# A change to a kernel

A Trainium2 kernel in raw Bass. Each change is traced through the code before it is run; then its result is given, and at the end why.

## The inputs

From the reference program:

~~~python
D_MODEL = 1024
BATCH = 1
SEQ = 2048
DEPTH = 1
DEC_BATCH = 1
DEC_SEQ = 32
PAST_LEN = 512
CHUNK = 64
WINDOW = 128
BAND_CHUNKS = WINDOW // CHUNK
CACHE_WIN = min(WINDOW, PAST_LEN)
HEAD_DIM = 64
N_Q_HEADS = 8
N_KV_HEADS = 2
GQA_GROUP = N_Q_HEADS // N_KV_HEADS
ATT_WIDTH = N_Q_HEADS * HEAD_DIM
KV_WIDTH = N_KV_HEADS * HEAD_DIM
ATT_SCALE = HEAD_DIM ** -0.5
RWKV_HEADS = 8
RWKV_HEAD = 64
RWKV_WIDTH = RWKV_HEADS * RWKV_HEAD
DECAY_LORA = 64
AAA_LORA = 64
GATE_LORA = 128
SHIFT_WIDTH = 3 * RWKV_WIDTH + DECAY_LORA + AAA_LORA + GATE_LORA
SHIFT_SPLITS = (RWKV_WIDTH, 2 * RWKV_WIDTH, 3 * RWKV_WIDTH,
                3 * RWKV_WIDTH + DECAY_LORA, 3 * RWKV_WIDTH + DECAY_LORA + AAA_LORA)
N_BRANCH = 2
GATE_WIDTH = N_BRANCH * D_MODEL
OFF_K = ATT_WIDTH
OFF_V = OFF_K + KV_WIDTH
OFF_RW = OFF_V + KV_WIDTH
OFF_GATE = OFF_RW + SHIFT_WIDTH
IN_WIDTH = OFF_GATE + GATE_WIDTH
D_FF = ((8 * D_MODEL + 3 * 256 - 1) // (3 * 256)) * 256
RMS_EPS = 1e-6
def setup_inputs(seed: int = 0) -> dict:
    key = jax.random.key(seed)
    ks = jax.random.split(key, 32)
    f32 = jnp.float32
    L = DEPTH
    nrm = lambda k, shape, scale: jax.random.normal(k, shape, f32) * scale
    return {
        'x_prompt': nrm(ks[0], (BATCH, SEQ, D_MODEL), 1.0),
        'x_sample': nrm(ks[1], (DEC_BATCH, DEC_SEQ, D_MODEL), 1.0),
        'cache_attn_k': nrm(ks[2], (L, DEC_BATCH, CACHE_WIN, N_KV_HEADS, HEAD_DIM), 1.0),
        'cache_attn_v': nrm(ks[3], (L, DEC_BATCH, CACHE_WIN, N_KV_HEADS, HEAD_DIM), 1.0),
        'state_rwkv': nrm(ks[4], (L, DEC_BATCH, RWKV_HEADS, RWKV_HEAD, RWKV_HEAD), 0.5),
        'state_shift': nrm(ks[5], (L, DEC_BATCH, 1, SHIFT_WIDTH), 1.0),
        'norm1_g': 1.0 + nrm(ks[6], (L, D_MODEL), 0.1),
        'w_in': nrm(ks[7], (L, D_MODEL, IN_WIDTH), D_MODEL ** -0.5),
        'attn_sinks': nrm(ks[8], (L, N_Q_HEADS), 1.0),
        'mu_shift': jax.random.uniform(ks[9], (L, SHIFT_WIDTH), f32),
        'w0': -1.0 + nrm(ks[10], (L, RWKV_WIDTH), 0.5),
        'w2': nrm(ks[11], (L, DECAY_LORA, RWKV_WIDTH), 0.5 * DECAY_LORA ** -0.5),
        'a0': nrm(ks[12], (L, RWKV_WIDTH), 0.1),
        'a2': nrm(ks[13], (L, AAA_LORA, RWKV_WIDTH), 0.5 * AAA_LORA ** -0.5),
        'g2': nrm(ks[14], (L, GATE_LORA, RWKV_WIDTH), GATE_LORA ** -0.5),
        'k_k': 1.0 + nrm(ks[15], (L, RWKV_WIDTH), 0.1),
        'k_a': 1.0 + nrm(ks[16], (L, RWKV_WIDTH), 0.1),
        'r_k': nrm(ks[17], (L, RWKV_HEADS, RWKV_HEAD), 0.1),
        'lnx_g': 1.0 + nrm(ks[18], (L, RWKV_WIDTH), 0.1),
        'lnx_b': nrm(ks[19], (L, RWKV_WIDTH), 0.02),
        'w_branch': nrm(ks[20], (L, N_BRANCH, ATT_WIDTH, D_MODEL), ATT_WIDTH ** -0.5),
        'w_out': nrm(ks[21], (L, D_MODEL, D_MODEL), D_MODEL ** -0.5),
        'norm2_g': 1.0 + nrm(ks[22], (L, D_MODEL), 0.1),
        'w_ffn_gate': nrm(ks[23], (L, D_MODEL, D_FF), D_MODEL ** -0.5),
        'w_ffn_up': nrm(ks[24], (L, D_MODEL, D_FF), D_MODEL ** -0.5),
        'w_ffn_down': nrm(ks[25], (L, D_FF, D_MODEL), D_FF ** -0.5),
        'final_norm_g': 1.0 + nrm(ks[26], (D_MODEL,), 0.1),
    }
def setup_inputs(seed=0):
    import zlib
    import numpy as np
    out = dict(_drawn_inputs(seed))
    spreads = {}
    factors = {'attn_sinks': 8.0, 'lnx_b': 8.0}
    for name, (base, spread) in spreads.items():
        noise = np.random.default_rng([zlib.crc32(name.encode()), seed]).standard_normal(out[name].shape)
        drawn = base * np.exp(spread * noise) if base else spread * noise
        out[name] = __import__('jax').numpy.asarray(drawn.astype(out[name].dtype))
    for name, factor in factors.items():
        out[name] = (out[name] * factor).astype(out[name].dtype)
    return out
~~~

## The kernel

This version passes the check below. Parts that the changes do not touch are left out, as marked.

~~~python
import itertools
from contextlib import ExitStack
import concourse.bass as bass
from concourse import mybir
F32 = mybir.dt.float32
F32R = mybir.dt.float32r
ALU = mybir.AluOpType
ACT = mybir.ActivationFunctionType
AX = mybir.AxisListType.X
D = 1024
CH = 64
NSAMP = 32
KD = D // 128
DFF = 2816
NFF = DFF // 128
GROUPS = (2, 4, 4, 4, 4, 4)
# ... lines 17 to 20 left out
BT = 512
NB = 4
MT = BT + NSAMP
HT = MT // 2
# ... lines 25 to 42 left out
M_ID, M_ONE, M_LM, M_YD, M_XD, M_HEAD, M_MEAN, NMAT = 0, 1, 2, 3, 4, 5, 6, 7
CV = CH + 1
NEG = -1e30
def width(b):
    return MT if b == NB - 1 else BT
def tokens(b):
    own = [(slice(0, BT), slice(CH + b * BT, CH + b * BT + BT))]
    return own + [(slice(BT, MT), slice(0, NSAMP))] if b == NB - 1 else own
# ... lines 51 to 57 left out
def group_unit(s):
    return U_FF + sum(2 * g + KD for g in GROUPS[:s])
NU = group_unit(len(GROUPS))
NRAW = 7
KEPT = ("G", "Fg", "Fu", "Fd")
def plane(s, k):
# ... lines 64 to 71 stand in the diff
        self.q = []
        self.h, self.cols = (2, HT) if width(b) > BT else (1, BT)
        self.half, self.spread = 0, self.h
    @property
    def last(self):
        return self.q[-1]
class Plan:
    def __init__(self):
        self.quanta, self.tiles, self.units, self.start, self.by = [], [], [], {}, {}
        self.slot, self.again, self.kept = [], [], {}
        self.product, self.made, self.where = {}, {}, {}
# ... lines 83 to 123 left out
        before = None
# ... lines 125 to 148 left out
        self.ring, self.before, latest = {}, {}, []
# ... lines 150 to 206 left out
    def first_of(self, j):
        return self.by["P0", NB - 1, j].q[0]
# ... lines 209 to 216 left out
    def ffn(self, b, open_end):
        self.begin("F", b)
        for s, g in enumerate(GROUPS):
            for j in range(g):
                if b == NB - 1 and sum(GROUPS[:s]) + j in SEVENS:
                    if j % 2 == 0:
                        self.seven(b, s, sum(GROUPS[:s]) + j)
                    continue
                at = [(what, b, sum(GROUPS[:s]) + j, group_unit(s) + 2 * j + i) for i, what in enumerate(("Fg", "Fu"))]
                if s == j == 0:
                    self.columns(*at)
                else:
                    for c in at:
                        self.column(*c)
                if s == 1 and j == 0:
                    self.down(b, 0)
            if b == NB - 1 and s == len(GROUPS) - 1:
                for f in range(2):
                    self.down(b, s, f)
            elif s and not (open_end and s == len(GROUPS) - 1):
                self.down(b, s)
    def down(self, b, s, half=None):
# ... lines 239 to 241 left out
        for first in range(0, KD, per):
# ... lines 243 to 246 left out
            source = [(group_unit(s) + 2 * g + first + d, g, 0) for d in range(per)]
# ... lines 248 to 302 left out
        self.sample, self.first = g == NB * NPAIR, g == 0
# ... lines 304 to 312 left out
        self.before = before
# ... lines 314 to 341 left out
        for p, after in zip(own, own[1:] + [None]):
# ... lines 343 to 361 left out
def run(*streams):
    heads = []
    for i, s in enumerate(streams):
        for tag in s:
            heads.append([tag, i, s])
            break
    while heads:
        head = min(heads, key=lambda x: x[0:2])
        for tag in head[2]:
            assert tag >= head[0], (tag, head[0])
            head[0] = tag
            break
        else:
            heads.remove(head)
# ... lines 376 to 381 left out
def hybrid_layer(nc, x, w, col, mats, loras, kv_cache, st_in, shift_in,
                 y, st_s, st_p, shift_s, shift_p, kv_s, kv_p):
    plan = Plan()
    pairs = pairs_of(plan)
    Q = plan.start
# ... lines 387 to 390 left out
    with ExitStack() as ctx:
        def sem(name):
            return ctx.enter_context(nc.semaphore(name))
# ... lines 394 to 426 left out
        xlast = place("xlast", [128, KD, MT], at_rw)
# ... lines 428 to 431 left out
        e1, acc, accn, rs = (new(n, [128, MT]) for n in ("e1", "acc", "accn", "rs"))
# ... lines 433 to 436 left out
        mat = new("mat", [128, M_HEAD, 128])
# ... lines 438 to 482 left out
        tph, tpl = ([place(f"{n}{i}", [128, 4, HT], at + 16 * HT * i, F32R) for i in range(4)]
                    for n, at in (("tph", at_m), ("tpl", at_m + KD * 4 * MT)))
        tpf = [place(f"tpf{i}", [128, HT], at_q + 4 * HT * i) for i in range(4)]
        sf = [place(f"sf{i}", [128, WP], at_rw + 8 * 4 * PW + 4 * WP * i) for i in range(4)]
        at_t = at_q + 16 * HT
        sl_at = [at_t + 4 * WP * i for i in range(5)] + [at_b + 8192, at_b + 8192 + 8 * MT, at_rw + 13 * 4 * PW]
        assert at_t + 20 * WP <= at_q + 4 * 4 * PW + 2 * 4 * KW and 4 * WP <= 4 * MT
# ... lines 490 to 492 left out
        up = place("up", [128, MT], at_b)
        p0, p2, u2, u3 = (place(n, [128, HT], at_b + 4 * MT + 4 * HT * i) for i, n in enumerate(("p0", "p2", "u2", "u3")))
        PS = ctx.enter_context(nc.psum_tensor("PS", [128, 8, 512], F32))
        ini, ld, cst_ld = sem("ini"), sem("ld"), sem("cst_ld")
        w_ld = [sem(f"w_ld{i}") for i in range(2)]
        kept_ld, kept_st = ([sem(f"{n}{i}") for i in range(4)] for n in ("kept_ld", "kept_st"))
        hi_done, lo_done = sem("hi_done"), sem("lo_done")
        dense = sem("dense_quanta")
        evac = {"V": sem("dve_evac"), "A": sem("act_evac")}
        xs_a, fix, lmu, lor, gp1, lead_kv = (sem(n) for n in ("xs_act", "xs_first", "lead_mu", "lora_in", "gate_in", "lead_kv"))
# ... lines 503 to 509 stand in the diff
        f_e, f_acc, f_hi, f_lo = sem("f_e"), sem("f_acc"), sem("f_hi"), sem("f_lo")
        f_t = sem("f_tanh")
        h_t, h_hi, h_lo = sem("h_t"), sem("h_hi"), sem("h_lo")
        raw_hi, raw_lo, raw_p, f_s, f_v = sem("raw_hi"), sem("raw_lo"), sem("raw_p"), sem("f_scaled"), sem("f_prod")
        n1_sq, n1_add, n1_ms, n1_rs = sem("n1_sq"), sem("n1_add"), sem("n1_ms"), sem("n1_rs")
        n2_sq, n2_add, n2_ms, n2_rs = sem("n2_sq"), sem("n2_add"), sem("n2_ms"), sem("n2_rs")
        V, A, G, Tn = sem("dve_front"), sem("act_front"), sem("pool_front"), sem("pe_front")
        V2, A2, G2, T2 = sem("dve_tail"), sem("act_tail"), sem("pool_tail"), sem("pe_tail")
        head_in = sem("head_in")
        aside_ld = [sem(f"aside_ld{i}") for i in range(4)]
        t_f, t_hi, t_lo = sem("t_sum"), sem("t_hi"), sem("t_lo")
        s_ld = [sem(f"s_ld{u}") for u in range(4)]
        s_made = [sem(f"s_made{u}") for u in range(4)]
        s_hi, s_lo, p_v, p_r = sem("s_hi"), sem("s_lo"), sem("p_sum"), sem("p_scaled")
        stp_out, st_ld, s_out = sem("stp_out"), sem("st_ld"), sem("s_out")
# ... lines 525 to 568 left out
        SUMS = [("X", 1), ("X", 2), ("N", 0), ("F", 0), ("N", 1), ("F", 1), ("N", 2), ("F", 2), ("F0", 3), ("F1", 3)]
        raw_out = [e1, acc]
        ring = [t[:] for t in (e1, acc, accn)] + [xin[:, 4 + i, :] for i in range(4)]
        rings = {"X": ring[0:2] + ring[3:7], "N": ring}
        def rate(what, b):
            return accn if (what, b) == ("X", 2) else rs
        def written_as(what, b):
            return KD * (X_FOR[b] if what == "X" else N2[b])
        def group_of(j):
            return sum(1 for g in itertools.accumulate(GROUPS) if g <= j)
        def act_plane(j):
            s = group_of(j)
            return plane(s, j - sum(GROUPS[:s]))
        def made_before(j, u):
            n = SEVENS.index(j)
            h = next(h for h, made in plan.made.items() if made == (SEVENS[n - 2], u))
# ... lines 585 to 591 stand in the diff
            return sum(1 for i in range(j + 1) if i not in SEVENS)
# ... lines 593 to 603 stand in the diff
            return Q["late", 0] + 36.0 + 12.0 * k + 2.5 * i
        def share(what, b):
            return slice(HT * int(what[1]), HT * int(what[1]) + HT) if what[1:] else slice(0, width(b))
        def final(what, b, k):
            return tile("Fd" + what[1:], b, (len(GROUPS) - 1) * KD + k)
        def mf(b):
            return SUMS.index(("F", b))
        def xs_count(b, i):
            return b * 2 * NRW + (3 if b == NB - 1 else 2) * (i + 1)
        def free_h(n1, b, k):
            if n1:
                if b == 0:
                    return 0
                return tile("Fu", b - 2, NFF - 1).last - KD + min(k + 1 if b >= NB - 1 else k, KD - 1) + 2
            return Q["F", b] - 2 * KD + 2 * k + 2
        def free_x(b, k):
            return Q["G", b] - 2 * KD + 2 * k + 2
# ... lines 621 to 631 left out
        def n2_tag(m, k, part):
            what, b = SUMS[m]
            if what == "X":
                z = Q["A", 0] + (62, 106)[m]
                if part in ("t", "hi", "lo"):
                    z = Q["G", b]
                    return z + {"t": -100.0 + 13.0 * k if k < 6 else -23.9 + 2 * k, "hi": -13.7 + 2 * k, "lo": -12.4 + 2 * k}[part]
                return z + {"ld": -22 + 2.5 * k, "sq": 5 * k, "add": 1.3 + 5 * k, "ms": 39.5, "ln": 41.0, "ex": 42.2}[part]
            if what == "N":
                if part in ("sq", "add"):
                    return tile("W", b, k).last + {"sq": 2.4, "add": 3.7}[part]
                if part in ("ms", "ln", "ex"):
                    return Q["A", b + 1] + {"ms": 4.5, "ln": 6.0, "ex": 7.2}[part]
                z = Q["F", b]
                return z + {"t": -26.0 + 1.3 * k if k < 7 else -11.9, "hi": -13.7 + 2 * k, "lo": -12.4 + 2 * k}[part]
            if part in ("sq", "add"):
                return final(what, b, k).last + {"sq": 2.2, "add": 3.5}[part]
            end = final(what, b, KD - 1).last
            return end + {"ms": 4.9, "ln": 6.2, "ex": 7.4, "t": 10.0 + 3 * k}[part]
        @block.sync
        def _(sp):
            def weights():
                for r, u in enumerate(plan.fresh):
# ... lines 655 to 657 left out
                    at = 0
                    for n, planes_, skip in plan.units[u]:
                        cols = slice(128 * at, 128 * (at + planes_))
                        sp.dma_start(raw[r % 2][:, cols], w[n, :, 128 * skip:128 * (skip + planes_)]).then_inc(w_ld[r % 2], 16)
                        at += planes_
# ... lines 663 to 672 stand in the diff
            def kept_aside():
                for h, i in plan.aside.items():
                    yield plan.first_of(SEVENS[-1]) + 28.4 + i
                    c, cols = kept_cols(h)
                    g = written[c, h % 2]
                    sp.wait_ge(dense, plan.first_of(SEVENS[-1]))
                    sp.wait_ge(kept_st[g % 4], piece_stores[g])
                    sp.dma_start(sh[0][i][:].bitcast(F32), kept_h[:, c, cols]).then_inc(aside_ld[i], 16)
                    sp.dma_start(sl[0][i][:].bitcast(F32), kept_l[:, c, cols]).then_inc(aside_ld[i], 16)
# ... lines 682 to 686 left out
            def keep():
                for h in piece_stores:
                    yield plan.rounded(h) + 3.0
                    c, cols = kept_cols(h)
                    sp.wait_ge(hi_done, plan.split(h) + 1)
                    sp.dma_start(kept_h[:, c, cols], wh[h % 4][:].bitcast(F32)).then_inc(kept_st[h % 4], 16)
                    sp.wait_ge(lo_done, plan.split(h) + 1)
                    sp.dma_start(kept_l[:, c, cols], wl[h % 4][:].bitcast(F32)).then_inc(kept_st[h % 4], 16)
            def kept_again():
                for h in piece_loads:
                    last, i = plan.before[h], plan.ring[h]
                    yield plan.piece[last][-1] + 1.2
                    c, cols = kept_cols(h)
# ... lines 700 to 704 left out
                    sp.dma_start(wh[i][:].bitcast(F32), kept_h[:, c, cols]).then_inc(kept_ld[i], 16)
                    sp.dma_start(wl[i][:].bitcast(F32), kept_l[:, c, cols]).then_inc(kept_ld[i], 16)
            def x_in():
                for n, b in enumerate((1, 2, 1, 2, 3)):
                    for k in range(KD):
                        if n == 0:
                            yield n2_tag(0, k, "ld")
                        elif n == 1:
                            yield n2_tag(0, k, "sq") + 2.0
                            sp.wait_ge(n2_sq, k + 1)
# ... lines 715 to 717 left out
                        else:
                            yield n1_tag(b, k, "ld")
                            if k == 0:
                                sp.wait_ge(dense, Q["B", b - 1])
                        into = xres_ if n < 3 else xin
                        for own, there in tokens(b):
                            sp.dma_start(into[:, k, own], x[:, k, there]).then_inc(xin_ld[k], 16)
            def x_res():
                for b in range(NB):
                    for k in range(KD):
# ... lines 728 to 730 left out
                        elif b < NB - 1:
                            yield n2_tag(mf(b - 1), k, "t") + 16.0
                            sp.wait_ge(y_st[k], 16 * b)
                        else:
                            yield Q["W", b] + 0.4 + 0.8 * k
                            if k == 0:
                                sp.wait_ge(dense, Q["W", b])
                        for own, there in tokens(b):
                            sp.dma_start(xres[b][:, k, own], x[:, k, there]).then_inc(xres_ld[k], 16)
# ... lines 740 to 746 left out
            def gates_in():
                for b in range(NB):
                    T = width(b)
                    for d, k in itertools.product(range(KD), range(2)):
                        if d < 2:
                            yield Q["B", b] + 0.1 + 0.2 * d + 0.1 * k
# ... lines 753 to 760 left out
                        sp.wait_ge(g_st[d], 32 * (GATE_TURN.index(b) + 1))
                        buf = (gb3 if b == NB - 1 else gb)[d % 2]
                        sp.dma_start(buf[:, k, 0:T], scr[b % 3][:, k * KD + d, 0:T]).then_inc(g_ld[d % 2][k], 16)
            def y_out():
                for b in range(NB - 1):
                    for k in range(KD):
                        yield n2_tag(mf(b), k, "t") + 1.0
                        sp.wait_ge(y_done, b * KD + k + 1)
# ... lines 769 to 780 stand in the diff
                for k in range(KD):
                    yield -99.0 + 0.5 * k
                    sp.dma_start(xin[:, k, 0:BT], x[:, k, CH:CH + BT]).then_inc(xin_ld[k], 16)
                yield -93.0
                sp.dma_start(mat[:], mats[:, 0:M_HEAD]).then_inc(ld, 16)
                sp.dma_start(q[:, 0, 0:128], mats[:, M_HEAD]).then_inc(ld, 16)
                cols = slice(C_SINK, C_SINK + 4)
                sp.dma_start(sinks[:, 0, :], col[:, cols]).then_inc(ld, 16)
                for par in range(2):
                    sp.dma_start(sinks[half_rows(1 - par), 1, :], col[half_rows(par), cols]).then_inc(ld, 16)
# ... lines 791 to 793 left out
                sp.dma_start(kv_s[:, :, 0:128 - NSAMP], kv_cache[:, :, NSAMP:128]).then_inc(s_out, 16)
# ... lines 795 to 798 left out
                sp.dma_start(kv_s[:, :, 128 - NSAMP:128], kvp[:, :, KS + CH:KS + CH + NSAMP]).then_inc(s_out, 16)
# ... lines 800 to 808 left out
                sp.dma_start(st[:, :, 0:CH], st_in).then_inc(st_ld, 16)
                p = pairs[-1]
                yield p.t("VAR", 0.5)
                sp.wait_ge(V2, p.at("V2", "so"))
                sp.dma_start(st_s, st[:, :, 0:CH]).then_inc(s_out, 16)
# ... lines 814 to 820 stand in the diff
                for n, (t, p, k) in enumerate(plan.quanta):
                    yield float(n)
                    piece, first = 2 * (n // KD) + p // 4, n == t.q[0]
                    if n == plan.piece[piece][0]:
                        if piece in plan.made:
# ... lines 826 to 838 left out
                    if n in plan.product:
# ... lines 840 to 869 left out
                    else:
# ... lines 871 to 873 left out
                        if t.stage != "Fd1" and n < tile(t.stage, b, s * KD).q[0] + KD:
                            pe.wait_ge(f_lo, NFF * b + sum(GROUPS[:s]) + k + 1)
                    cols = slice(128 * (p % 4), 128 * (p % 4) + 128)
# ... lines 877 to 883 left out
            def part_product(n, t, p, k, piece, first):
                j, m = plan.product[n]
                if j == SEVENS[0] and m in (2, 3, 5, 6):
                    pe.wait_ge(t_lo, 4 * k + 4)
# ... lines 888 to 895 left out
                cols = slice(128 * (p % 4), 128 * (p % 4) + 128)
# ... lines 897 to 900 left out
            def norm_sum(b, s, one):
                if b < NB - 1:
                    return pe.matmul(PS[:, one, 0:BT], mat[:, M_ONE], s[:, 0:BT], start=True, stop=True)
                for f in range(2):
                    mm = pe.matmul(PS[:, 6 + f, 0:HT], mat[:, M_ONE], s[:, f * HT:f * HT + HT], start=True, stop=True)
                return mm
            def norms1():
                for u, b in enumerate(USES):
                    yield n1_tag(b, 0, "ms")
                    if b == 0:
                        pe.wait_ge(ld, LDALL)
                    pe.wait_ge(n1_sq, KD * u + 1)
                    pe.wait_ge(n1_add, (KD - 1) * (u + 1))
                    if b == NB - 1:
                        pe.wait_ge(n2_rs, 2 * (mf(b - 2) + 1))
                    norm_sum(min(b, NB - 1), nsum, 6).then_inc(n1_ms, 1)
# ... lines 917 to 922 stand in the diff
                        pe.wait_ge(n2_rs, 1)
                    if what[0] == "F" and b >= NB - 2:
                        pe.wait_ge(n1_rs, 2 * len(USES))
                    if what[1:]:
                        pe.matmul(PS[:, 6 + int(what[1]), 0:HT], mat[:, M_ONE], accn[:, share(what, b)],
                                  start=True, stop=True).then_inc(n2_ms, 1)
                    else:
                        norm_sum(b, accn, 7).then_inc(n2_ms, 1)
# ... lines 931 to 949 left out
            def fronts():
                for pr in pairs:
                    yield from front(pr)
            def tails():
                for pr in pairs:
                    yield from tail(pr)
# ... lines 956 to 1232 left out
        def _(act):
# ... lines 1234 to 1242 left out
            def rounding():
                for h in (2 * u + i for u in plan.fresh for i in range(2)):
                    yield plan.rounded(h)
                    r, u = plan.split(h) // 2, h // 2
                    act.wait_ge(w_ld[r % 2], unit_loads[u])
                    if h >= 4:
                        act.wait_ge(dense, plan.piece[h - 4][-1] + 1)
                    if plan.is_kept(h - 4):
                        act.wait_ge(kept_st[h % 4], piece_stores[h - 4])
                    src = raw[r % 2][:, WP * (h % 2):WP * (h % 2) + WP]
                    act.activation(wh[h % 4][:], src, ACT.Copy).then_inc(hi_done, 1)
            def shifted():
                for b in range(NB):
                    for i in range(NRW):
# ... lines 1257 to 1270 left out
                        if b == NB - 1:
                            act.activation(shs[:, i:i + 1], PS[:, bank(t) + 1, HT - 1:HT], ACT.Copy).then_inc(xs_a, 1)
# ... lines 1273 to 1279 left out
            def gate_tanh():
                for n, b in enumerate(GATE_TURN):
                    for i in range(2 * KD):
                        t = tile("G", b, i)
                        yield t.last + 1.05
                        act.wait_ge(dense, t.last + 1)
                        if i >= 4:
                            act.wait_ge(g_st[(i - 4) % KD], 32 * n + 16 * ((i - 4) // KD + 1))
                        elif n in (1, 2):
                            act.wait_ge(g_st[i + 4], 32 * n)
                        tanh_table()
                        act.activation(view(gst[:, i % 4, 0:width(b)], b), psv(t), ACT.Tanh, scale=0.5).then_inc(evac["A"], 1)
            def merged():
                for b in range(NB):
                    T = width(b)
                    for d in range(KD):
                        yield tile("Br", b, d).last + 3.2
                        act.wait_ge(m_sum, b * KD + d + 1)
                        act.activation(mh[b][:, d, 0:T], acc[:, 0:T], ACT.Copy).then_inc(m_hi, 1)
            def ffn():
                for b in range(NB):
                    T = width(b)
                    for j in range(NFF):
# ... lines 1303 to 1307 left out
                        if j:
                            act.wait_ge(f_acc, b * NFF + j)
# ... lines 1310 to 1312 left out
                        if b == NB - 1:
                            act.wait_ge(f_s, whole(j))
                            act.activation(e2[:, 0:T], e1[:, 0:T], ACT.Tanh, scale=0.5).then_inc(f_t, 1)
                        else:
                            act.activation(view(e1[:, 0:T], b), psv(t), ACT.Tanh, scale=0.5).then_inc(f_t, 1)
                        yield tile("Fu", b, j).last + (3.4 if b == NB - 1 else 2.3)
                        act.wait_ge(f_acc, b * NFF + j + 1)
# ... lines 1320 to 1327 left out
            def sevens():
                for i, j in enumerate(SEVENS):
                    q0 = plan.first_of(j)
                    for what, after, out in (("P0", 4, p0), ("P2", 12, p2)):
                        t = tile(what, NB - 1, j)
                        yield q0 + after + 0.05
                        act.wait_ge(dense, q0 + after)
                        if i and what == "P0":
                            act.wait_ge(*freed(tile("P3", NB - 1, SEVENS[i - 1])))
                        elif i:
                            act.wait_ge(p_v, 2 * i)
                        act.activation(out[:], psv(t), ACT.Copy).then_inc(evac["A"], 1)
                    yield q0 + 23.8
                    act.wait_ge(p_r, 4 * i + 2)
                    act.wait_ge(f_v, j)
                    tanh_table()
                    act.activation(e2[:, 0:MT], e1[:, 0:MT], ACT.Tanh, scale=-0.5).then_inc(f_t, 1)
            def sevens_done():
                for j in SEVENS:
                    yield after(j, 33.4)
                    act.wait_ge(f_acc, (NB - 1) * NFF + j + 1)
                    act.activation(fh[NB - 1][:, act_plane(j), 0:MT], acc[:, 0:MT], ACT.Copy).then_inc(f_hi, 1)
            def sums_rounded():
                for n, j in enumerate(SEVENS):
                    for u in range(4):
                        yield sum_tag(j, u) + 2.6
                        if n == u == 0:
                            act.wait_ge(t_lo, 16)
                            act.wait_ge(n1_rs, 2 * len(USES))
                        if n == 1 and u == 0:
                            for k in range(KD):
                                act.wait_ge(y_st[k], 16 * (NB - 1))
                        if n >= 2:
                            act.wait_ge(dense, made_before(j, u) + 1)
                        act.wait_ge(s_ld[u], 16 * (n + 1))
                        act.activation(sh[n % 2][u][:], sf[u][:], ACT.Copy).then_inc(s_hi, 1)
            def halves():
                for k in range(4):
                    for i in range(4):
                        yield half_tag(k, i) + 1.6
                        act.wait_ge(t_f, 6 * k + (2, 3, 5, 6)[i])
                        if k == i == 0:
                            act.wait_ge(dense, Q["late", 0])
                        act.activation(tph[i][:, k, :], tpf[i][:], ACT.Copy).then_inc(t_hi, 1)
            def raw_first():
                for k in range(KD):
                    yield n1_tag(0, k, "rawhi")
                    act.wait_ge(xin_ld[k], loads(0))
                    act.activation(mh[0][:, k, :], xin[:, k, 0:BT], ACT.Copy, scale=cst[:, C_N1 + k:C_N1 + k + 1]).then_inc(raw_hi, 1)
            def norm1():
# ... lines 1378 to 1418 left out
            def norm2(which):
                sq = [acc, e1]
                for m in which:
                    what, b = SUMS[m]
                    own = share(what, b)
                    for k in range(KD):
                        yield n2_tag(m, k, "sq")
                        if what == "X":
                            act.wait_ge(xin_ld[k], X_LOADED[b])
                            if m and k == 0:
                                act.wait_ge(n2_ms, 1)
# ... lines 1430 to 1437 left out
                        if k == 1 and what[0] == "F":
                            act.wait_ge(f_lo, NFF * (b + 1))
                        if k == 1 and what == "N":
                            act.wait_ge(m_lo, KD * (b + 1))
                        if k >= 3:
                            act.wait_ge(n2_add, (KD - 1) * m + k - 2)
                        out = accn if k == 0 else sq[k % 2]
                        act.activation(out[:, own], xres[b][:, k, own], ACT.Square).then_inc(n2_sq, 1)
                    yield n2_tag(m, 0, "ln")
                    act.wait_ge(n2_ms, m + 1)
                    if what == "F":
                        act.wait_ge(h_t, KD * (N2[b] + 1))
                    done = sum(KD for w_, _ in SUMS[:m] if w_ == "F")
                    sum_ = PS[:, 6 + int(what[1]), 0:HT] if what[1:] else PS[:, 7, 0:BT]
                    if done:
                        act.wait_ge(y_done, done)
# ... lines 1454 to 1464 left out
            def fronts():
                for pr in pairs:
                    yield from front(pr)
            def tails():
                for pr in pairs:
                    yield from tail(pr)
# ... lines 1471 to 1556 left out
            def tail(pr):
# ... lines 1558 to 1580 left out
                log_table()
                go("v1", fl(oo), PS[:, 7, 0:4 * W], ACT.Ln, bias=bias[:, 1:2], scale=1.0 / 64)
                act.wait_ge(A2, pr.at("A2", "v1"))
                go("v2", fl(oo), fl(oo), ACT.Exp, scale=-0.5)
                yield pr.t("VAR", 1.95 if pr.closing else 2.95)
# ... lines 1586 to 1595 stand in the diff
                for b in range(NB):
                    yield Q["A", b] + 2.2
                    if b:
                        pool.wait_ge(xs_a, xs_count(b - 1, NRW - 1))
                        if b > 1:
# ... lines 1601 to 1603 left out
                        pool.tensor_copy(kvp[:, :, 0:CH], kvp[:, :, BT:BT + CH]).then_inc(lead_kv, 1)
                    if b == NB - 1:
                        pool.tensor_tensor(shmu[:], shin[:], cst[:, C_MU:C_MU + NRW], ALU.mult).then_inc(lmu, 1)
            def fronts():
                for pr in pairs:
                    yield from front(pr)
            def tails():
                for pr in pairs:
                    yield from tail(pr)
# ... lines 1613 to 1676 left out
                step.end()
            def halves_rest():
                for k in range(4):
                    for i in range(4):
                        yield half_tag(k, i) + 3.0
# ... lines 1682 to 1700 stand in the diff
                    else:
                        pool.dma_start(out, part).then_inc(s_made[u], 16)
            def scaled_sevens():
                for n, j in enumerate(SEVENS):
                    for what, out, cols, at in (("P1", e1, slice(0, HT), 10.2), ("P4", e1, slice(HT, MT), 21.5),
                                                (None, up, slice(HT, MT), 26.6), ("P6", up, slice(0, HT), 29.4)):
# ... lines 1707 to 1711 left out
                        pool.tensor_tensor(out[:, cols], out[:, cols], nrs[:, cols], ALU.mult).then_inc(p_r, 1)
            pool.wait_ge(ld, LDALL)
            run(leads(), fronts(), tails(), halves_rest(), weight_sums(), scaled_sevens())
        @block.vector
        def _(dve):
# ... lines 1717 to 1735 left out
            def ffn_rest():
                for b in range(NB):
                    T = width(b)
                    for j in range(NFF):
# ... lines 1740 to 1743 left out
                        dve.wait_ge(f_hi, b * NFF + j + 1)
# ... lines 1745 to 1763 left out
            def projections():
                for b in range(NB):
                    for i in range(NRW):
                        t = tile("A", b, i)
                        if b == 0 and i < NRAW:
# ... lines 1769 to 1772 left out
                            dve.tensor_tensor(out[:, 0:BT], psv(t), nrs[:, 0:BT], ALU.mult).then_inc(raw_p, 1)
# ... lines 1774 to 1776 left out
                            lerp(rw[:, i, 1:BT], out[:, 0:BT - 1], i).then_inc(evac["V"], 1)
# ... lines 1778 to 1781 left out
                        if t.h == 1:
                            lerp(rw[:, i, 1:BT], PS[:, k, 0:BT - 1], i).then_inc(evac["V"], 1)
                        else:
                            lerp(rw[:, i, 1:HT + 1], PS[:, k, 0:HT], i)
                            lerp(rw[:, i, HT + 1:BT], PS[:, k + 1, 0:BT - HT - 1], i)
                            lerp(rw[:, i, BT + 1:MT], PS[:, k + 1, BT - HT:HT - 1], i).then_inc(evac["V"], 1)
# ... lines 1788 to 1817 left out
            def merged():
# ... lines 1819 to 1859 left out
            def ffn():
# ... lines 1861 to 1925 left out
            def sevens_done():
                for i, j in enumerate(SEVENS):
                    n = (NB - 1) * NFF + j
                    yield after(j, 26.4)
                    dve.wait_ge(f_t, n + 1)
                    dve.scalar_tensor_tensor(out=e1[:, 0:MT], in0=e2[:, 0:MT], scalar=-1.0, in1=e1[:, 0:MT],
                                             op0=ALU.add, op1=ALU.mult).then_inc(f_v, 1)
                    yield after(j, 31.3)
                    dve.wait_ge(f_v, j + 1)
                    dve.wait_ge(p_r, 4 * i + 4)
                    dve.wait_ge(f_lo, n)
                    dve.tensor_tensor(acc[:, 0:MT], e1[:, 0:MT], up[:, 0:MT], ALU.mult).then_inc(f_acc, 1)
                    yield after(j, 35.2)
                    dve.wait_ge(f_hi, n + 1)
                    dve.tensor_tensor(fl[NB - 1][:, act_plane(j), 0:MT], acc[:, 0:MT], fh[NB - 1][:, act_plane(j), 0:MT],
                                      ALU.subtract).then_inc(f_lo, 1)
# ... lines 1942 to 1947 left out
            def halves():
                b = NB - 1
                for k in range(4):
# ... lines 1951 to 1953 left out
                    if k == 0:
# ... lines 1955 to 1958 left out
                        dve.wait_ge(dense, Q["late", 0])
                    else:
                        dve.wait_ge(t_lo, 4 * k)
                    x1, x2, z1, z2 = (xlast[:, d, c0:c0 + HT] for d in (k, k + 4) for c0 in (0, HT))
                    dve.tensor_tensor(tpf[0][:], x2, x1, ALU.subtract).then_inc(t_f, 1)
                    dve.wait_ge(t_f, 6 * k + 1)
                    dve.tensor_scalar(tpf[0][:], tpf[0][:], c(k), None, ALU.mult).then_inc(t_f, 1)
                    yield half_tag(k, 1)
                    dve.wait_ge(t_f, 6 * k + 2)
                    dve.scalar_tensor_tensor(out=tpf[1][:], in0=z2, scalar=c(k + 4), in1=tpf[0][:],
                                             op0=ALU.mult, op1=ALU.subtract).then_inc(t_f, 1)
                    yield half_tag(k, 2)
                    dve.tensor_scalar(tpf[2][:], x2, c(k), None, ALU.mult).then_inc(t_f, 1)
                    dve.wait_ge(t_f, 6 * k + 4)
                    dve.scalar_tensor_tensor(out=tpf[2][:], in0=z2, scalar=c(k + 4), in1=tpf[2][:],
                                             op0=ALU.mult, op1=ALU.subtract).then_inc(t_f, 1)
                    yield half_tag(k, 3)
                    dve.scalar_tensor_tensor(out=tpf[3][:], in0=z1, scalar=c(k + 4), in1=tpf[1][:],
                                             op0=ALU.mult, op1=ALU.subtract).then_inc(t_f, 1)
            def scaled_pair(b, j, T):
# ... lines 1979 to 1984 left out
                else:
                    dve.wait_ge(f_acc, b * NFF + j)
                dve.tensor_tensor(view(e1[:, 0:T], b), psv(t), r, ALU.mult).then_inc(evac["V"], 1)
# ... lines 1988 to 1990 left out
                dve.wait_ge(f_t, b * NFF + j + 1)
# ... lines 1992 to 1995 left out
                if j:
                    dve.wait_ge(f_lo, b * NFF + j)
# ... lines 1998 to 2000 left out
                dve.tensor_tensor(acc[:, 0:T], acc[:, 0:T], e1[:, 0:T], ALU.mult).then_inc(f_acc, 1)
            def raw_first():
                for k in range(KD):
                    yield n1_tag(0, k, "rawlo")
                    dve.wait_ge(raw_hi, k + 1)
                    raw_rest(ml[0][:, k, :], xin[:, k, 0:BT], C_N1 + k, mh[0][:, k, :]).then_inc(raw_lo, 1)
            def raw_rest(out, src, c, hi):
                return dve.scalar_tensor_tensor(out=out, in0=src, scalar=cst[:, c:c + 1], in1=hi, op0=ALU.mult, op1=ALU.subtract)
            def norm1():
                for u, b in enumerate(USES):
                    T = width(min(b, NB - 1))
                    if b == NB:
                        yield from last_raw(b, u, T)
                        continue
                    for k in range(1, KD):
                        yield n1_tag(b, k, "add")
                        if b == 0 and k == 1:
                            dve.wait_ge(ld, LDALL)
                        dve.wait_ge(n1_sq, KD * u + k + 1)
                        if k > 1:
                            dve.wait_ge(n1_add, (KD - 1) * u + k - 1)
                        dve.tensor_tensor(nsum[:, 0:T], nsum[:, 0:T], nt[k % 2][:, 0:T], ALU.add).then_inc(n1_add, 1)
                    for k in range(KD):
                        yield n1_tag(b, k, "t")
                        dve.wait_ge(n1_rs, 2 * (u + 1))
                        if k >= 2:
                            dve.wait_ge(h_lo, KD * N1[b] + k - 1)
                        scaled(nt[k % 2][:, 0:T], xin[:, k, 0:T], C_N1, k, nrs[:, 0:T]).then_inc(h_t, 1)
            def last_raw(b, u, T):
                for k in range(KD):
                    yield n1_tag(b, k, "rawlo")
                    dve.wait_ge(h_hi, KD * N2[NB - 1] + k + 1)
                    raw_rest(hl[NB - 1][:, k, 0:T], xlast[:, k, 0:T], C_N2 + k, hh[NB - 1][:, k, 0:T]).then_inc(h_lo, 1)
                    if k:
                        yield n1_tag(b, k, "add")
                        dve.wait_ge(n1_sq, KD * u + k + 1)
                        if k > 1:
                            dve.wait_ge(n1_add, (KD - 1) * u + k - 1)
                        dve.tensor_tensor(nsum[:, 0:T], nsum[:, 0:T], nt[k % 2][:, 0:T], ALU.add).then_inc(n1_add, 1)
            def norm2(which):
                sq = [acc, e1]
# ... lines 2042 to 2048 stand in the diff
                            dve.wait_ge(n2_add, (KD - 1) * m + k - 1)
                        dve.tensor_tensor(accn[:, own], accn[:, own], sq[k % 2][:, own], ALU.add).then_inc(n2_add, 1)
                    for k in range(KD):
                        yield n2_tag(m, k, "t")
                        dve.wait_ge(n2_rs, 2 * (m + 1))
                        xr = xres[b][:, k, own]
                        if what[0] == "F":
                            scaled(xr, xr, C_NF, k, rs[:, own]).then_inc(y_done, 1)
                            continue
                        buffers, gain = rings[what], C_N1 if what == "X" else C_N2
                        if k >= len(buffers):
                            dve.wait_ge(h_lo, written_as(what, b) + k - len(buffers) + 1)
                        if (what, b) == ("X", 1):
                            dve.wait_ge(xin_ld[k], 64)
                        scaled(buffers[k % len(buffers)][:, own], xr, gain, k, rate(what, b)[:, own]).then_inc(h_t, 1)
            def fronts():
                for pr in pairs:
                    yield from front(pr)
            def tails():
                for pr in pairs:
                    yield from tail(pr)
# ... lines 2070 to 2279 left out
            def tail(pr):
# ... lines 2281 to 2302 left out
                def output(c):
                    dve.wait_ge(T2, pr.at("T2", f"o2{c}"))
                    for par, name in enumerate(("E", "O")):
                        r, there = half_rows(par), half_rows(1 - par)
# ... lines 2307 to 2371 left out
def kernel(**inputs):
# ... lines 2373 to 2395 left out
    first = 0
# ... lines 2397 to 2406 left out
    def cols(v):
# ... lines 2408 to 2450 left out
~~~

## The check

Each version is built for the chip and then run in the instruction-level simulator with its race detector on. The run must end, and the outputs must be finite and agree with the reference within bounds. A version can fail by a data race, a semaphore race, a deadlock, NaN or inf, wrong values, a read of memory that it has not written, or a refusal by the build. The simulator fills memory that was never written with NaN and refuses most reads of bytes that still belong to an earlier tile.

## Change 1, to the kernel above

~~~diff
--- before.py
+++ after.py
@@ -64,8 +64,7 @@
     return k + 2 if s == 0 else k
 MADE = {2: 0, 3: 1, 4: 2, 5: 3}
 OWN_BANK = {"P0": (0, 0), "P1": (1, 1), "P2": (1, 0), "P3": (0, 1), "P4": (1, 0), "P5": (0, 0), "P6": (0, 1)}
-FIRST7 = 2
-SEVENS = [j for s in range(FIRST7, len(GROUPS)) for j in range(sum(GROUPS[:s]), sum(GROUPS[:s + 1]))]
+SEVENS = list(range(4, NFF))
 class Tile:
     def __init__(self, stage, b, i, n):
         self.stage, self.b, self.i, self.n = stage, b, i, n
@@ -503,7 +502,7 @@
         xin_ld = [sem(f"xin_ld{k}") for k in range(KD)]
         xres_ld = [sem(f"xres_ld{k}") for k in range(KD)]
         y_st = [sem(f"y_st{k}") for k in range(KD)]
-        y_done = sem("y_done")
+        y_done, ys_st = sem("y_done"), sem("ys_st")
         g_st = [sem(f"g_st{k}") for k in range(KD)]
         g_ld = [[sem(f"g_ld{i}_{k}") for k in range(2)] for i in range(2)]
         m_sum, m_hi, m_lo = sem("m_sum"), sem("m_hi"), sem("m_lo")
@@ -585,7 +584,7 @@
             return plan.piece[h][-1] if n >= 2 else None
         def sum_tag(j, u):
             n = SEVENS.index(j)
-            if n % 4 < 2:
+            if n < 2 or plan.first_of(SEVENS[n - n % 2]) > plan.first_of(SEVENS[n - 1 - n % 2]) + 28:
                 return plan.first_of(SEVENS[n - n % 2]) - (58.0, 28.0)[n % 2] + 5.0 * u
             return plan.first_of(SEVENS[n - 2]) + 13.0 + 4.5 * u
         def whole(j):
@@ -593,11 +592,11 @@
         def after(j, at):
             q0 = plan.first_of(j)
             return q0 + (at if at < 28 or q0 + 28 in plan.product else 28 + (at - 28) / 2)
-        SUM_GROUPS = list(range(FIRST7, len(GROUPS)))
+        SUM_RUNS = [(s, list(js)) for s, js in itertools.groupby(SEVENS, group_of)]
         SUM_STEPS = ((0, (1, 0)), (3, (0, 0)), (0, (1, 1)), (3, (1, 0)), (1, 0), (1, (0, 0)), (2, 1), (2, (0, 1)))
         def sums_tag(i):
-            b, i = divmod(i, 4 * len(SUM_GROUPS))
-            return Q["B", b] + 6.0 + 16.0 * i
+            b, i = divmod(i, 4 * len(SUM_RUNS))
+            return Q["F", b + 1] + 6.0 + 464.0 / (4 * len(SUM_RUNS)) * i
         def made_sum(j, u):
             return 4 * SEVENS.index(j) + u + 1
         def half_tag(k, i):
@@ -663,10 +662,10 @@
             def sums_in():
                 for n, j in enumerate(SEVENS):
                     for u in range(4):
-                        yield max(sum_tag(j, u) - 9.0, sum_tag(SEVENS[n - 1], u) + 5.0 if n else -100.0)
+                        yield max(sum_tag(j, u) - 18.0, sum_tag(SEVENS[n - 1], u) + 5.0 if n else -100.0)
                         if n == 0:
                             sp.wait_ge(dense, Q["late", 0])
-                            sp.wait_ge(s_made[u], 16 * 2 * len(SUM_GROUPS))
+                            sp.wait_ge(s_made[u], 16 * 2 * len(SUM_RUNS))
                         else:
                             sp.wait_ge(s_lo, 4 * (n - 1) + u + 1)
                         sp.dma_start(sf[u][:], summed[:, u, n, :]).then_inc(s_ld[u], 16)
@@ -769,12 +768,16 @@
                         for own, there in tokens(b):
                             sp.dma_start(y[:, k, there], xres[b][:, k, own]).then_inc(y_st[k], 16)
                 first = CH + (NB - 1) * BT
-                for f, cols in enumerate((((0, HT, first),), ((HT, BT, first + HT), (BT, MT, 0)))):
-                    for k in range(KD):
-                        yield n2_tag(len(SUMS) - 2 + f, k, "t") + 1.0
-                        sp.wait_ge(y_done, (NB - 1 + f) * KD + k + 1)
-                        for a, z, there in cols:
-                            sp.dma_start(y[:, k, there:there + z - a], xlast[:, k, a:z]).then_inc(y_st[k], 16)
+                for k in range(KD):
+                    yield n2_tag(len(SUMS) - 2, k, "t") + 1.0
+                    sp.wait_ge(y_done, (NB - 1) * KD + k + 1)
+                    sp.dma_start(y[:, k, first:first + HT], xlast[:, k, 0:HT]).then_inc(y_st[k], 16)
+                for k in range(0, KD, 2):
+                    yield n2_tag(len(SUMS) - 1, k, "t") + 1.0
+                    sp.wait_ge(y_done, NB * KD + k + 1)
+                    sp.dma_start(y[:, k, first + HT:first + BT], xlast[:, k, HT:BT]).then_inc(y_st[k], 16)
+                sp.wait_ge(y_done, NB * KD + KD)
+                sp.dma_start(y[:, :, 0:NSAMP], xlast[:, :, BT:MT]).then_inc(ys_st, 16)
             def small():
                 yield -100.0
                 sp.dma_start(cst[:], col).then_inc(cst_ld, 16)
@@ -814,7 +817,8 @@
             run(small(), weights(), keep(), kept_again(), kept_aside(), sums_in(), x_in(), x_res(), gates_out(), gates_in(), y_out())
             sp.wait_ge(s_out, 16 * 6)
             for k in range(KD):
-                sp.wait_ge(y_st[k], 16 * (NB - 1 + 3))
+                sp.wait_ge(y_st[k], 16 * (NB - 1 + 2))
+            sp.wait_ge(ys_st, 16)
         @block.tensor
         def _(pe):
             def product():
@@ -917,6 +921,13 @@
             def norms2():
                 for m, (what, b) in enumerate(SUMS):
                     yield n2_tag(m, 0, "ms")
+                    if m == len(SUMS) - 1:
+                        pe.wait_ge(n2_add, (KD - 1) * m + KD - 2)
+                        pe.matmul(PS[:, 7, 0:HT], mat[:, M_ONE], accn[:, share(what, b)], start=True, stop=False)
+                        yield n2_tag(m, 0, "ms") + 0.5
+                        pe.wait_ge(n2_sq, KD * (m + 1))
+                        pe.matmul(PS[:, 7, 0:HT], mat[:, M_ONE], e1[:, share(what, b)], start=False, stop=True).then_inc(n2_ms, 1)
+                        continue
                     pe.wait_ge(n2_sq, KD * m + 1)
                     pe.wait_ge(n2_add, (KD - 1) * (m + 1))
                     if m == 1:
@@ -1586,10 +1597,16 @@
                 act.wait_ge(V2, pr.at("V2", "gate"))
                 go("rwh", rwh[:, :, pr.c0:pr.c0 + W], v4(op), ACT.Copy)
                 step.end()
+            def y_odd():
+                first = CH + (NB - 1) * BT + HT
+                for k in range(1, KD, 2):
+                    yield n2_tag(len(SUMS) - 1, k, "t") + 1.0
+                    act.wait_ge(y_done, NB * KD + k + 1)
+                    act.dma_start(y[:, k, first:first + BT - HT], xlast[:, k, HT:BT]).then_inc(y_st[k], 16)
             log_table()
             act.wait_ge(cst_ld, 16)
             act.wait_ge(ini, NINI)
-            run(rounding(), raw_first(), shifted(), gate_tanh(), merged(), ffn(), norm1(), norm2((0,)), norm2((1,)), norm2(range(2, len(SUMS) - 1)), norm2((len(SUMS) - 1,)), fronts(), tails(), halves(), sums_rounded(), sevens(), sevens_done())
+            run(rounding(), raw_first(), shifted(), gate_tanh(), merged(), ffn(), norm1(), norm2((0,)), norm2((1,)), norm2(range(2, len(SUMS) - 1)), norm2((len(SUMS) - 1,)), fronts(), tails(), halves(), sums_rounded(), sevens(), sevens_done(), y_odd())
         @block.gpsimd
         def _(pool):
             def leads():
@@ -1682,19 +1699,19 @@
                         pool.wait_ge(t_hi, 4 * k + i + 1)
                         pool.tensor_tensor(tpl[i][:, k, :], tpf[i][:], tph[i][:, k, :], ALU.subtract).then_inc(t_lo, 1)
             def weight_sums():
-                for i, (s, (u, source)) in enumerate(itertools.product(SUM_GROUPS, SUM_STEPS)):
+                for i, ((s, js), (u, source)) in enumerate(itertools.product(SUM_RUNS, SUM_STEPS)):
                     yield sums_tag(i)
-                    n0, g = SEVENS.index(sum(GROUPS[:s])), GROUPS[s]
+                    n0, g = SEVENS.index(js[0]), len(js)
                     out = summed[:, u, n0:n0 + g, :]
-                    done = 2 * SUM_GROUPS.index(s)
-                    if i % 8 >= 2 or s != SUM_GROUPS[0]:
+                    done = 2 * (i // 8)
+                    if i >= 2:
                         pool.wait_ge(s_made[u], 16 * (done + sum(1 for v, _ in SUM_STEPS[:i % 8] if v == u)))
                     if isinstance(source, int):
                         pool.wait_ge(s_made[source], 16 * (done + 2))
                         pool.dma_start(out, summed[:, source, n0:n0 + g, :]).then_inc(s_made[u], 16)
                         continue
                     row, half = source
-                    first = group_unit(s) + row
+                    first = group_unit(s) + 2 * (js[0] - sum(GROUPS[:s])) + row
                     part = w[first:first + 2 * g - 1:2, :, WP * half:WP * half + WP].rearrange("n p c -> p n c")
                     if any(v == u for v, _ in SUM_STEPS[:i % 8]):
                         pool.dma_start(out, part, accum_op=ALU.add).then_inc(s_made[u], 16)
@@ -2042,7 +2059,7 @@
                 for m in which:
                     what, b = SUMS[m]
                     own = share(what, b)
-                    for k in range(1, KD):
+                    for k in range(1, KD - 1 if m == len(SUMS) - 1 else KD):
                         yield n2_tag(m, k, "add")
                         dve.wait_ge(n2_sq, KD * m + k + 1)
                         if k > 1:
~~~

### Trace

1. The hunks in order.
 - `SEVENS`: 6..21 (16 entries) becomes 4..21 (18).
 - New semaphore `ys_st`.
 - `sum_tag`: new test for the early tags; `first_of(...) - (58.0, 28.0)` stays.
 - `SUM_RUNS` replaces `SUM_GROUPS`; `sums_tag` moves to `Q["F", b + 1]`.
 - `sums_in`: lead of 18 instead of 9; `s_made` count by runs.
 - `y_out`: last block split between SP and `y_odd` on ACT, samples in one DMA on `ys_st`; final waits follow.
 - `norms2`, last m: two accumulating matmuls into PSUM bank 7; DVE drops its seventh add.
 - `weight_sums`: run lengths, `first`, `done`.

2. Where do the quanta of the last block fall? A column tile is KD = 8 quanta, a column pair 16. In `ffn(3)`, s = 0 gives j = 0, 1 (32 quanta). Then s = 1 gives j = 0 (16), `self.down(b, 0)` (2 × 8 = 16) and j = 1 (16). So `first_of(4)` is Q["F",3] + 80. Formerly j = 4, 5 took 32 more and `down(b, 1)` another 32, putting `first_of(6)` at F + 144. The first seven is thus 64 quanta earlier. The pair 4, 5 is 2 × 28 = 56 quanta, seven whole units, and `j % 2 == 0` starts it at local j = 2.

3. Do activation planes collide? `plane` gives group 0 planes 2, 3, and j = 4, 5 also take 2, 3. `down(b, 0)` precedes the sevens on PE. The `P0` copy waits `dense` q0 + 4, and `f_acc` follows from it, so the overwrite comes after that read. Ordered.

4. Weight sums. `group_of(4)` = 1 (of the running sums 2, 6, ..., only 2 <= 4). Runs are (1, [4, 5]) and four runs of four: 5 runs, 40 steps. Each u occurs twice per run, hence `16 * 2 * 5` = 160 in `sums_in`. For run 0, `first = group_unit(1) + 2 * 2 + row`, the Fg/Fu units of j = 4, and the slice `first:first + 3:2` has two units, matching g = 2. At i = 2, u = 0 waits 16; at i = 8 it waits 32. Each DMA waits for the previous writer of its u, so the accumulates are serialized. The size of `summed` is on left-out lines.

5. The last norm. DVE adds k = 1..6, so `n2_add` reaches 63 + 6 = 69, which is the PE wait `(KD - 1) * m + KD - 2` with m = 9. Square k = 7 goes to `sq[1]` = `e1`, and PE waits `n2_sq` 80 before reading `e1`. The group is start=True, then start=False, in bank 7, columns 0:HT, with one `n2_ms` increment, and ACT waits 10. ACT's k = 7 write into `e1` waits `n2_add` 68, the add of k = 5. The `n1_rs` wait skipped by `continue` was already passed by F0 on the same queue. These counts agree.

6. Output stores. Each `y_st[k]` gets 3 from earlier blocks, one from the first half and one from the second, so 16 × 5 = `16 * (NB - 1 + 2)`. Odd k come from ACT after `y_done` 32 + k + 1, even k from SP. The sample DMA waits 40, and `ys_st` is awaited at the end. A DMA from the ACT queue is legal. No loss here.

7. Tags of the sums after the first pair: is `sum_tag` monotone, and are its buffers free? With q4 = `first_of(4)`, `first_of(6)` = q4 + 56 + 32 = q4 + 88. That exceeds `first_of(5)` + 28 = q4 + 56, so j = 6 is at q4 + 30 + 5u and j = 7 at q4 + 60 + 5u. `made_before` for j = 6 lies inside q4..q4 + 27, and for j = 7 inside q4 + 28..q4 + 55. Next, j = 8 is at `first_of(6)` + 13. The order holds.

8. The first pair: j = 4 is at q4 − 58 = F + 22, formerly F + 86. On ACT, `sums_rounded` yields `sum_tag(j, u) + 2.6` = F + 24.6, and at n = u = 0 issues `act.wait_ge(t_lo, 16)`. Can ACT afford to wait there? `t_lo` is raised by pool in `halves_rest`, after `pool.wait_ge(t_hi, 4 * k + i + 1)`; `t_hi` is raised by ACT's own `halves`. Hence all sixteen `halves` copies must stand before this wait in ACT's program. Their tags are `half_tag(k, i) + 1.6`, that is Q["late",0] + 36 + 12k + 2.5i + 1.6: first late + 37.6, last late + 81.1. `run` merges streams by tag, so order is safe only if late + 81.1 < F + 24.6, or late < F − 56.5. Before, the bound was late + 81.1 < F + 88.6.

9. Where is "late"? Its `begin` is on a left-out line. Printed lines bracket it. The copies overwrite `tph` at `at_m`, four tensors totalling KD·4·MT bytes, with `tpl` one such size further on; by name and size that is the merged pair `mh`/`ml`, read by the W matmuls. They are guarded by `act.wait_ge(dense, Q["late", 0])`, so late likely does not precede the end of W of block 3. Between that and F of block 3, the printed plan offers one filler: the last `down` that `open_end` withholds from block 2, 4 × 8 = 32 quanta. That fits `norms2` making the F sum of block 2 wait for every `n1_rs`. It also fits `half_tag`'s offset of 36, just past 32. Then late = F − 32: the copies run from F + 5.6 to F + 49.1, and the old wait at F + 88.6 was clear of them.

10. With that placement ACT reaches F + 24.6 having issued the copies at F + 5.6, 8.1, 10.6 and 13.1 (k = 0), and 17.6, 20.1, 22.6 (k = 1, i = 0..2). The copy k = 1, i = 3 is at F + 25.1, behind the wait. `t_hi` stops at 7, so pool can raise `t_lo` to 7 at most, and ACT wants 16. ACT's queue is in order, so nothing frees it. PE then starves on ACT's evacuations, and the run stands. If late were F itself, the block would come with no copy issued.

11. Could `sums_in` or the `y_st` 48 wait fail first? `sums_in` for j = 4 is at F + 4 and waits only `dense` late and `s_made`. The `y_st` wait at n = 1 is behind the blocked one. Neither precedes it.

12. Weighed: the norm split, stores and weight sums close by their counts. The one fault found is the ACT self-wait on `t_lo` 16, moved 64 tags earlier while `half_tag` stayed. It holds on every schedule unless "late" begins more than 56 quanta before F, which an unprinted line leaves possible. The forecast is a deadlock.

Verdict before the run: it deadlocks (chance of passing: 37 in 100).

### Result

The version deadlocked.

~~~text
DeadlockException: Deadlock detected!
simulate(): machine quiescent with 25 timeline(s) still parked — deadlock:
  core 0 I-25306: parked on SemWait { wait: SyncWait { sync_type: semaphore, id: 107, ant_name: Some("kept_ld2"), wait_mode: sem_ge_imm, wait_value: Some(2976), wait_reg: None }, receive_overhead_ns: 12 }
  core 0 I-32946: parked on SemWait { wait: SyncWait { sync_type: semaphore, id: 201, ant_name: Some("t_lo"), wait_mode: sem_ge_imm, wait_value: Some(16), wait_reg: None }, receive_overhead_ns: 4 }
  core 0 I-3384: parked on SemWait { wait: SyncWait { sync_type: semaphore, id: 148, ant_name: Some("y_done"), wait_mode: sem_ge_imm, wait_value: Some(23), wait_reg: None }, receive_overhead_ns: 0 }
  core 0 I-34077: parked on SemWait { wait: SyncWait { sync_type: semaphore, id: 200, ant_name: Some("t_hi"), wait_mode: sem_ge_imm, wait_value: Some(8), wait_reg: None }, receive_overhead_ns: 35 }
[cut]
~~~

## Trying a fix

Steps 8 to 10 found it: I-32946's `t_lo` 16 is ACT's wait, I-34077's `t_hi` 8 is pool's, with exactly seven copies issued, so `late` = F − 32 fits. The message is cut. The first pair's `sum_tag` must put ACT past F + 49.1.

~~~diff
--- before.py
+++ after.py
@@ -585,5 +585,7 @@
         def sum_tag(j, u):
             n = SEVENS.index(j)
-            if n < 2 or plan.first_of(SEVENS[n - n % 2]) > plan.first_of(SEVENS[n - 1 - n % 2]) + 28:
+            if n < 2:
+                return plan.first_of(SEVENS[0]) - (32.0, 12.0)[n] + 5.0 * u
+            if plan.first_of(SEVENS[n - n % 2]) > plan.first_of(SEVENS[n - 1 - n % 2]) + 28:
                 return plan.first_of(SEVENS[n - n % 2]) - (58.0, 28.0)[n % 2] + 5.0 * u
             return plan.first_of(SEVENS[n - 2]) + 13.0 + 4.5 * u
~~~

ACT's first sum moves to F + 50.6, after its last copy at F + 49.1. The tags stay ascending: j = 4 at F + 48 to F + 63, j = 5 at F + 68 to F + 83, j = 6 from F + 110. The sums of j = 5 precede its products at F + 108. The main risk is that the first deadlock hides a race over buffers now used earlier, or a fault in the new stores; the left-out lines prevent ruling these out. Chance of passing: 72 in 100.

The patched version passed the check.

The patched version passed, which agrees with the cause; it was not run on a chip. The patch cures the fault: ACT's wait now follows its sixteen copies. It gives up part of the earlier start, as j = 4's sums begin 32 quanta before `first_of(4)` instead of 58, and j = 5's 12 instead of 28. `late` = F − 32 was inferred past a left-out line. No hunk was tested alone.

## Why change 1 failed

An in-order engine must not wait for a count that, directly or through other engines, needs its own later instructions. The dependence comes from the code; the Trainium skill's page on the PSUM buffer calls ScalarE's queue strict FIFO. Before the change, the wait's tag, F + 88.6, stood behind all sixteen copies. A chip would hang too (not run).

The trace in hindsight. The forecast was right. Step 8 decided it, by the 64-quanta move and ACT's dependence on its own `halves`. Step 9 placed "late" at F − 32 by inference from the printed lines around a left-out one; step 10's count from it agrees with the message and settles the doubt left in step 12. Step 10's "PE then starves on ACT's evacuations" is not shown: the `kept_ld2` wait is for loads that SP issues, and SP is the one that waits on `y_done` 23 in `y_out`. The counts in steps 2, 4, 5, 6 and 7 recount correctly, and the patched version passed with those hunks in place. The size of `summed` and the base addresses of the overlays are on left-out lines.

To carry over. When a change moves one tag-ordered stream of an in-order engine against another, earlier or later, check the waits in both for a count that depends, directly or through other engines, on the other stream, and compare the two streams' tags by number.
